# A change to a kernel

A Trainium2 kernel in raw Bass for eight cores. Each change is traced through the code before it is run; then its result is given, and at the end why.

## The reference

~~~python
import math
import jax, jax.numpy as jnp
from jax import lax
import numpy as np
D_MODEL = 1024
BATCH = 16
SEQ = 2048
DEPTH = 4
CHUNK = 64
D_MIX = D_MODEL
LRU_HEADS = 8
LRU_WIDTH = D_MIX // 2
LRU_HEAD_DIM = LRU_WIDTH // LRU_HEADS
SC_GROUPS = 8
SC_WIDTH = D_MIX - LRU_WIDTH
SC_GROUP_DIM = SC_WIDTH // SC_GROUPS
LRU_CONV = 4
SC_CONV = 3
MLP_CONV = 3
D_FF = 3 * D_MODEL
LRU_C = 8.0
IN_COLS = 2 * LRU_WIDTH + 3 * SC_WIDTH
EPS = 1e-6
kernel_name = "hybrid_rglru_shortconv_convffn_trunk"
def rms_norm(x, g):
    xf = x.astype(jnp.float32)
    y = xf * lax.rsqrt(jnp.mean(xf * xf, axis=-1, keepdims=True) + EPS)
    return (y * g.astype(jnp.float32)).astype(x.dtype)
def causal_dwconv(x, w, b=None):
    k_width = w.shape[0]
    s = x.shape[1]
    xp = jnp.pad(x, ((0, 0), (k_width - 1, 0), (0, 0)))
    y = xp[:, 0:s] * w[0]
    for k in range(1, k_width):
        y = y + xp[:, k:k + s] * w[k]
    if b is not None:
        y = y + b
    return y
def block_diag_linear(x, w, b):
    bsz, s, _ = x.shape
    h, dh, _ = w.shape
    xh = x.reshape(bsz, s, h, dh)
    y = jnp.einsum('bshd,hde->bshe', xh, w) + b
    return y.reshape(bsz, s, h * dh)
def linear_scan(a, b):
    def combine(left, right):
        a_l, b_l = left
        a_r, b_r = right
        return a_l * a_r, a_r * b_l + b_r
    _, h = lax.associative_scan(combine, (a, b), axis=1)
    return h
def rg_lru(x, w_a, b_a, w_x, b_x, lam):
    xf = x.astype(jnp.float32)
    r = jax.nn.sigmoid(block_diag_linear(xf, w_a.astype(jnp.float32), b_a.astype(jnp.float32)))
    i = jax.nn.sigmoid(block_diag_linear(xf, w_x.astype(jnp.float32), b_x.astype(jnp.float32)))
    log_a = -LRU_C * r * jax.nn.softplus(-lam.astype(jnp.float32))
    a = jnp.exp(log_a)
    mult = jnp.sqrt(jnp.clip(-jnp.expm1(2.0 * log_a), 0.0, None))
    h = linear_scan(a, mult * (i * xf))
    return h.astype(x.dtype)
def setup_inputs(seed: int = 0) -> dict:
    key = jax.random.key(seed)
    ks = jax.random.split(key, 24)
    f32 = jnp.float32
    def nrm(k, shape, fan_in):
        return jax.random.normal(k, shape, f32) * (fan_in ** -0.5)
    def gain(k, shape):
        return 1.0 + 0.05 * jax.random.normal(k, shape, f32)
    def bias(k, shape):
        return 0.01 * jax.random.normal(k, shape, f32)
    u = jax.random.uniform(ks[7], (DEPTH, LRU_WIDTH), f32, 0.9, 0.999)
    s = u ** (1.0 / LRU_C)
    lam = jnp.log(s) - jnp.log1p(-s)
    return {
        "x": jax.random.normal(ks[0], (BATCH, SEQ, D_MODEL), f32),
        "norm1_g": gain(ks[1], (DEPTH, D_MODEL)),
        "w_in": nrm(ks[2], (DEPTH, D_MODEL, IN_COLS), D_MODEL),
        "lru_conv_w": nrm(ks[3], (DEPTH, LRU_CONV, LRU_WIDTH), LRU_CONV),
        "lru_conv_b": bias(ks[4], (DEPTH, LRU_WIDTH)),
        "lru_w_a": nrm(ks[5], (DEPTH, LRU_HEADS, LRU_HEAD_DIM, LRU_HEAD_DIM), LRU_HEAD_DIM),
        "lru_b_a": bias(ks[6], (DEPTH, LRU_HEADS, LRU_HEAD_DIM)),
        "lru_w_x": nrm(ks[8], (DEPTH, LRU_HEADS, LRU_HEAD_DIM, LRU_HEAD_DIM), LRU_HEAD_DIM),
        "lru_b_x": bias(ks[9], (DEPTH, LRU_HEADS, LRU_HEAD_DIM)),
        "lru_lambda": lam,
        "sc_conv_w": nrm(ks[10], (DEPTH, SC_CONV, SC_WIDTH), SC_CONV),
        "lru_out_g": gain(ks[11], (DEPTH, LRU_WIDTH)),
        "sc_out_g": gain(ks[12], (DEPTH, SC_WIDTH)),
        "w_out": nrm(ks[13], (DEPTH, D_MIX, D_MODEL), D_MIX),
        "norm2_g": gain(ks[14], (DEPTH, D_MODEL)),
        "mlp_w_up": nrm(ks[15], (DEPTH, D_MODEL, D_FF), D_MODEL),
        "mlp_w_gate": nrm(ks[16], (DEPTH, D_MODEL, D_FF), D_MODEL),
        "mlp_conv_w": nrm(ks[17], (DEPTH, MLP_CONV, D_FF), MLP_CONV),
        "mlp_conv_b": bias(ks[18], (DEPTH, D_FF)),
        "mlp_w_down": nrm(ks[19], (DEPTH, D_FF, D_MODEL), D_FF),
        "final_g": gain(ks[20], (D_MODEL,)),
    }
def reference(x, norm1_g, w_in, lru_conv_w, lru_conv_b, lru_w_a, lru_b_a, lru_w_x, lru_b_x,
              lru_lambda, sc_conv_w, lru_out_g, sc_out_g, w_out, norm2_g, mlp_w_up, mlp_w_gate,
              mlp_conv_w, mlp_conv_b, mlp_w_down, final_g):
    h = x
    for l in range(DEPTH):
        u = rms_norm(h, norm1_g[l])
        proj = jnp.einsum('bsd,dc->bsc', u, w_in[l])
        o = 0
        lru_x = proj[..., o:o + LRU_WIDTH]; o += LRU_WIDTH
        lru_gate = proj[..., o:o + LRU_WIDTH]; o += LRU_WIDTH
        sc_b = proj[..., o:o + SC_WIDTH]; o += SC_WIDTH
        sc_c = proj[..., o:o + SC_WIDTH]; o += SC_WIDTH
        sc_v = proj[..., o:o + SC_WIDTH]
        xa = causal_dwconv(lru_x, lru_conv_w[l], lru_conv_b[l])
        ya = rg_lru(xa, lru_w_a[l], lru_b_a[l], lru_w_x[l], lru_b_x[l], lru_lambda[l])
        ya = ya * jax.nn.gelu(lru_gate, approximate=True)
        yb = sc_b * causal_dwconv(sc_c * sc_v, sc_conv_w[l])
        y = jnp.concatenate([rms_norm(ya, lru_out_g[l]), rms_norm(yb, sc_out_g[l])], axis=-1)
        h = h + jnp.einsum('bsc,cd->bsd', y, w_out[l])
        v = rms_norm(h, norm2_g[l])
        up = jnp.einsum('bsd,df->bsf', v, mlp_w_up[l])
        gate = jnp.einsum('bsd,df->bsf', v, mlp_w_gate[l])
        act = jax.nn.gelu(causal_dwconv(up, mlp_conv_w[l], mlp_conv_b[l]), approximate=True) * gate
        h = h + jnp.einsum('bsf,fd->bsd', act, mlp_w_down[l])
    return rms_norm(h, final_g)
~~~

## The kernel

This version passes the check below. Parts that the changes do not touch are left out, as marked.

~~~python
import numpy as np
from contextlib import ExitStack
import concourse.bass as bass
import concourse.mybir as mybir
from concourse.bass_utils import run_bass_kernel_spmd
F32 = mybir.dt.float32
BF16 = mybir.dt.bfloat16
AF = mybir.ActivationFunctionType
ALU = mybir.AluOpType
D = 1024
S = 2048
L = 4
NCORES = 8
SPC = 2
N = 512
NTS = S // N
KC = D // 128
NF = 24
EPS = 1e-6
SLOT = 1024
PIECE = 4 * SLOT
NPA = 7
NPM = 18
P_G1, P_CW, P_CB, P_BA, P_BX, P_LAM, P_SW, P_GA, P_GB, P_G2, P_MW, P_MB, P_FG = (
    0, 8, 24, 28, 32, 36, 40, 52, 56, 60, 68, 140, 164)
P_MD, P_M1, P_LD, P_L1, P_L2, P_SD, P_S1, NPV = 172, 220, 244, 256, 264, 268, 276, 280
SET_G = "gelu_apprx_tanh_and_others"
SET_E = "natural_log_exp_and_others"
class Eng:
    def __init__(self, name, h, sem, is_dma=False):
        self.name, self.h, self.sem, self.is_dma = name, h, sem, is_dma
        self.count = 0
        self.known = {}
        self.snaps = {}
class Buf:
    __slots__ = ("name", "w", "r", "ap")
    def __init__(self, name, ap=None):
        self.name = name
        self.ap = ap
        self.w = None
        self.r = {}
class Sched:
    def _deps(self, reads, writes):
        deps = {}
        def add(e, t):
            if e.is_dma:
                t = e.count
            if t > deps.get(e, 0):
                deps[e] = t
        for b in reads:
            if b.w is not None:
                add(*b.w)
        for b in writes:
            if b.w is not None:
                add(*b.w)
            for e, t in b.r.items():
                add(e, t)
        return deps
    def _wait(self, eng, deps):
        order = sorted(deps.items(), key=lambda it: it[0].is_dma)
        for e, t in order:
            if e is eng and eng.name == "pe":
                continue
            if t > eng.known.get(e, 0):
                eng.h.wait_ge(e.sem, t)
                self._learn(eng, e, t)
    def _learn(self, eng, e, t):
        known = eng.known
        if t > known.get(e, 0):
            known[e] = t
        for x, u in e.snaps.get(t, {}).items():
            if u > known.get(x, 0):
                known[x] = u
    def _mark(self, eng, tk, reads, writes):
        for b in reads:
            if tk > b.r.get(eng, 0):
                b.r[eng] = tk
        for b in writes:
            b.w = (eng, tk)
            b.r = {}
    def op(self, eng, reads, writes, fn):
        self._wait(eng, self._deps(reads, writes))
        ins = fn()
        eng.count += 1
        ins.then_inc(eng.sem, 1)
        eng.snaps[eng.count] = {x: u for x, u in eng.known.items() if x is not eng}
        self._mark(eng, eng.count, reads, writes)
    def dma(self, q, chan, reads, writes, fn):
        self._wait(q, self._deps(reads, writes))
        ins = fn()
        chan.count += 16
        ins.then_inc(chan.sem, 16)
        chan.snaps[chan.count] = {x: u for x, u in q.known.items() if x is not chan}
        self._mark(chan, chan.count, reads, writes)
class Pool:
    def __init__(self, name, bufs):
        self.name, self.bufs = name, bufs
        self.at = [0.0] * len(bufs)
        self.free = [True] * len(bufs)
    def best(self):
        i = None
        for k, f in enumerate(self.free):
            if f and (i is None or self.at[k] < self.at[i]):
                i = k
        return i
class Val:
    __slots__ = ("pool", "slot", "buf", "last_w", "since", "left", "end")
    def __init__(self, pool=None, buf=None):
        self.pool, self.buf = pool, buf
        self.slot = None
        self.last_w = None
        self.since = []
        self.left = 0
        self.end = 0.0
    @property
    def ap(self):
        return self.buf.ap
class Task:
    __slots__ = ("eng", "occ", "lat", "uses", "outs", "fn", "aset", "lane", "seq", "npred", "succ", "ready",
                 "start", "xfer", "tail")
class Graph:
    def __init__(self):
        self.tasks = []
    def add(self, eng, cost, uses, outs, fn, aset=None, lane=0, xfer=0.0, after=(), behind=None):
        t = Task()
        t.eng, (t.occ, t.lat) = eng, cost
        t.uses, t.outs, t.fn, t.aset, t.lane = uses, outs, fn, aset, lane
        t.seq = len(self.tasks)
        t.succ, t.npred, t.ready, t.xfer, t.tail = [], 0, 0.0, xfer, []
        if behind is not None:
            behind.tail.append(t)
            t.npred += 1
        preds = {}
        for v in uses:
            if v.last_w is not None:
                preds[v.last_w.seq] = v.last_w
        for v in outs:
            if v.last_w is not None:
                preds[v.last_w.seq] = v.last_w
            for r in v.since:
                preds[r.seq] = r
        for p in after:
            preds[p.seq] = p
        preds.pop(t.seq, None)
        for p in preds.values():
            p.succ.append(t)
            t.npred += 1
        for v in uses:
            v.since.append(t)
        for v in outs:
            v.last_w = t
            v.since = []
        for v in set(uses) | set(outs):
            v.left += 1
        self.tasks.append(t)
        return t
TABLE = 1.3
HOLD = 6.0
MARGIN = {0: 0.4, 1: 0.25}
def arrange(graph):
    engines = ("pe", "act", "dve", "pool", "sp")
    ready = {e: [] for e in engines}
    free = {e: 0.0 for e in engines}
# ... lines 164 to 170 left out
    def begin(t):
        at = t.ready
        if t.eng == "pe":
            at += MARGIN[t.lane]
        for v in t.outs:
            if v.pool is not None and v.slot is None:
                i = v.pool.best()
                if i is None:
                    return None
                if v.pool.at[i] > at:
                    at = v.pool.at[i]
        return at
# ... lines 183 to 207 left out
    while left:
# ... lines 209 to 247 left out
        for s in t.succ:
# ... lines 249 to 252 left out
            if s.npred == 0:
                ready[s.eng].append(s)
                touched.add(s.eng)
        for s in t.tail:
            if at > s.ready:
                s.ready = at
            s.npred -= 1
            if s.npred == 0:
                ready[s.eng].append(s)
                touched.add(s.eng)
        for x in touched:
            picks[x] = choose(x)
    graph.span = max(free.values())
    graph.busy = busy
    return order
C_MM = 0.2165
A_PS, A_PSB, A_PSS, A_SB, A_SBB, A_TINY = (0.50, 0.68), (0.59, 0.77), (0.68, 0.86), (0.54, 0.72), (0.71, 0.89), (0.18, 0.34)
G_TT = (1.2, 1.4)
FIRST = "dve"
HOW = ("dve", "dve", "dve")
V_TT, V_ST, V_SCAN, V_TINY = (0.61, 0.78), (0.67, 0.84), (1.20, 1.38), (0.11, 0.26)
def build_nc():
    nc = bass.Bass("TRN2", target_bir_lowering=False)
    es = ExitStack()
    def dram(name, shape, dt=F32, kind="ExternalInput"):
        return nc.dram_tensor(name, shape, dt, kind=kind).ap()
    xT = dram("xT", [SPC, D, S])
    pvec = dram("pvec", [128, L, NPV])
    bdw = dram("bdw", [128, L * 1024])
    w_a = dram("w_a", [L, NPA, 128, PIECE])
    w_m = dram("w_m", [L, NPM, 128, PIECE])
    yT = dram("yT", [SPC, D, S], kind="ExternalOutput")
    ca = dram("ca", [L, NPA, 128, PIECE], BF16, "Internal")
    cm = dram("cm", [L, NPM, 128, PIECE], BF16, "Internal")
    def sb(name, shape, dt=F32):
        return es.enter_context(nc.sbuf_tensor(name, shape, dt))
    def sem(name):
        return es.enter_context(nc.semaphore(name))
    eng = {
        "pe": Eng("pe", nc.tensor, sem("s_pe")),
        "act": Eng("act", nc.scalar, sem("s_act")),
        "dve": Eng("dve", nc.vector, sem("s_dve")),
        "pool": Eng("pool", nc.gpsimd, sem("s_pool")),
        "sp": Eng("sp", nc.sync, sem("s_sp")),
    }
    sc = Sched()
    def chan(name):
        return Eng(name, None, sem("c_" + name), is_dma=True)
    NTA, NTM, NRM, NRA = 13, 4, 5, 3
    h_sb = [sb(f"h{s}", [128, KC, N]) for s in range(SPC)]
    v_sb = [sb(f"v{s}", [128, KC, N], BF16) for s in range(SPC)]
    act_sb = sb("actb", [128, NF, N], BF16)
    yy_sb = sb("yy", [128, KC, N], BF16)
# ... lines 306 to 327 left out
    ps_t = [es.enter_context(nc.psum_tensor(f"ps{i}", [128, N], F32)) for i in range(8)]
    def pool(name, tiles):
        return Pool(name, [Buf(f"{name}{i}", t) for i, t in enumerate(tiles)])
# ... lines 331 to 333 left out
    p_rm, p_ra = pool("rm", rm_sb), pool("ra", ra_sb)
    def fixed(name):
        return Val(buf=Buf(name))
    hv = [[fixed(f"h{s}_{k}") for k in range(KC)] for s in range(SPC)]
    vv = [[fixed(f"v{s}_{k}") for k in range(KC)] for s in range(SPC)]
    av = [fixed(f"a{f}") for f in range(NF)]
    yv = [fixed(f"y{k}") for k in range(KC)]
    v_tlu = [[fixed(f"tlu{s}_{f}") for f in range(NF)] for s in range(SPC)]
    v_tll = [[fixed(f"tll{s}_{j}") for j in range(4)] for s in range(SPC)]
    v_tlc = [[fixed(f"tlc{s}_{j}") for j in range(4)] for s in range(SPC)]
    v_cru = [[fixed(f"cru{s}_{l}") for l in range(L)] for s in range(SPC)]
    v_crl = [[fixed(f"crl{s}_{l}") for l in range(L)] for s in range(SPC)]
    v_crc = [[fixed(f"crc{s}_{l}") for l in range(L)] for s in range(SPC)]
    v_sth = [[[fixed(f"sth{s}_{l}_{j}") for j in range(4)] for l in range(L)] for s in range(SPC)]
    v_scr, v_pv, v_der, v_tmp, v_cst, v_ones = (fixed(n) for n in
                                               ("scr", "pv", "der", "tmp", "cst", "ones"))
    v_bd = [fixed(f"bd{l}") for l in range(L)]
    v_ca = [[fixed(f"ca{l}_{p}") for p in range(NPA)] for l in range(L)]
    v_cm = [[fixed(f"cm{l}_{p}") for p in range(NPM)] for l in range(L)]
    c_pv, c_bd = chan("pv"), [chan(f"bd{l}") for l in range(L)]
    c_x = [[chan(f"x{s}_{k}") for k in range(KC)] for s in range(SPC)]
    c_rm, c_sm = [chan(f"rm{i}") for i in range(NRM)], [chan(f"sm{i}") for i in range(NRM)]
    c_rf = [chan(f"rf{i}") for i in range(NRM)]
    c_ru = [chan(f"ru{i}") for i in range(NRA)]
    c_ra, c_sa = [chan(f"ra{i}") for i in range(NRA)], [chan(f"sa{i}") for i in range(NRA)]
    c_out = [chan(f"out{i}") for i in range(NTA)]
    g = Graph()
    def bufs(vals):
        return [v.buf for v in vals]
    def op(e, cost, reads, writes, fn, aset=None, lane=0):
        def go():
            sc.op(eng[e], bufs(reads), bufs(writes), fn)
        return g.add(e, cost, reads, writes, go, aset, lane)
    def mm(n, reads, bank, pairs, lane, start=True, stop=True, after=()):
        def go():
            pe = eng["pe"]
            sc._wait(pe, sc._deps(bufs(reads), [bank.buf]))
            ins = None
            for i, (lhsT, rhs) in enumerate(pairs()):
                ins = nc.tensor.matmul(bank.ap[:, :], lhsT, rhs, start=(start and i == 0),
                                       stop=(stop and i == n - 1))
            pe.count += 1
            ins.then_inc(pe.sem, 1)
            pe.snaps[pe.count] = {x: u for x, u in pe.known.items() if x is not pe}
            sc._mark(pe, pe.count, bufs(reads), [bank.buf])
        occ = n * C_MM
        g.add("pe", (occ, occ + 0.25), reads, [bank], go, None, lane, 0.0, after)
    def dma(q, ch, reads, writes, fn, xfer, lane=0, behind=None):
        def go():
            sc.dma(eng[q], ch(), bufs(reads), bufs(writes), fn)
        return g.add(q, (0.55, 0.6) if q == "pool" else (0.08, 0.1), reads, writes, go, None, lane, xfer, (), behind)
    def pcol(l, c):
        return pv_sb[:, l, c:c + 1]
    def dcol(l, i, j):
        return der_sb[:, l, i, j:j + 1]
    vec, sca, ten = nc.vector, nc.scalar, nc.tensor
    def stt(reads, writes, out, in0, scalar, in1, op0=ALU.mult, op1=ALU.add, lane=0, cost=V_ST):
        op("dve", cost, reads, writes, lambda: vec.scalar_tensor_tensor(
            out=out(), in0=in0(), scalar=scalar, in1=in1(), op0=op0, op1=op1), None, lane)
    def tt(reads, writes, out, in0, in1, alu, lane=0, cost=V_TT):
        return op("dve", cost, reads, writes, lambda: vec.tensor_tensor(out=out(), in0=in0(), in1=in1(), op=alu), None, lane)
    def act(reads, writes, out, in_, func, cost, aset=None, lane=0, bias=None, scale=None):
        kw = {}
        if bias is not None:
            kw["bias"] = bias
        if scale is not None:
            kw["scale"] = scale
        op("act", cost, reads, writes, lambda: sca.activation(out=out(), in_=in_(), func=func, **kw), aset, lane)
    dma("sp", lambda: c_pv, [], [v_pv], lambda: nc.sync.dma_start(out=pv_sb[:, :, :], in_=pvec), 1.0)
    def load_x(s, t, held=()):
        for k in range(KC):
            dma("sp", lambda k=k: c_x[s][k], list(held), [hv[s][k]], lambda k=k: nc.sync.dma_start(
                out=h_sb[s][:, k, :], in_=xT[s, k * 128:(k + 1) * 128, t * N:(t + 1) * N]), 0.9)
# ... lines 407 to 411 left out
    lam = pv_sb[:, :, P_LAM:P_LAM + 4]
    op("act", A_TINY, [v_pv], [v_tmp], lambda: sca.activation(
        out=tmp_sb[:, :, :], in_=lam, func=AF.Exp, scale=-1.0), SET_E)
    op("act", A_TINY, [v_tmp, v_cst], [v_tmp], lambda: sca.activation(
        out=tmp_sb[:, :, :], in_=tmp_sb[:, :, :], func=AF.Ln, bias=cst_sb[:, 1:2], scale=1.0), SET_E)
    for idx, col in ((0, P_BA), (1, P_BX)):
        op("dve", V_TINY, [v_pv], [v_der], lambda idx=idx, col=col: vec.tensor_scalar(
            out=der_sb[:, :, idx, :], in0=pv_sb[:, :, col:col + 4], scalar1=0.5, scalar2=None, op0=ALU.mult))
    for idx, mul in ((2, 4.0), (3, -4.0)):
        op("dve", V_TINY, [v_tmp], [v_der], lambda idx=idx, mul=mul: vec.tensor_scalar(
            out=der_sb[:, :, idx, :], in0=tmp_sb[:, :, :], scalar1=mul, scalar2=None, op0=ALU.mult))
    def halves(ap):
        return ap.rearrange("p (a b) -> p a b", b=2048)
    def load_bd(l, held):
        dma("pool", lambda: c_bd[l], held, [v_bd[l]], lambda: nc.gpsimd.dma_start(
            out=bd_sb[:, l, :, :, :].rearrange("p g j c -> p (g j c)"), in_=bdw[:, l * 1024:(l + 1) * 1024]), 1.8)
    last = {}
    def ring(first, l, count, pl, src, cache, vc, cl, cs, lane, cf):
        out = []
        for p in range(count):
            if first:
                early = lane == 0 and l == 0
                pool_, land, keep = (p_rm, c_rf, c_sm) if early and p >= NRA else (pl, cf, cs)
                v = Val(pool=pool_)
                behind = last.get("first" if l == 0 else pl)
                held = [hv[0][5]] if early and p == 0 else []
                d = dma("pool", lambda v=v, land=land: land[v.slot], held, [v], lambda v=v, p=p: nc.gpsimd.dma_start(
                    out=halves(v.ap[:, :]), in_=halves(src[l, p])), 6.2, lane, behind)
                last[pl] = last["first"] = d
                if lane == 0 and p == 0:
                    load_bd(l, [])
                if early and p == NRA:
                    load_x(1, 0, [v])
                dma("sp", lambda v=v, keep=keep: keep[v.slot], [v], [vc[l][p]], lambda v=v, p=p: nc.sync.dma_start(
                    out=cache[l, p], in_=v.ap[:, :]), 3.2, lane)
            else:
                v = Val(pool=pl)
                behind = last.get(pl)
                last[pl] = dma("sp", lambda v=v: cl[v.slot], [vc[l][p]], [v], lambda v=v, p=p: nc.sync.dma_start(
                    out=v.ap[:, :], in_=cache[l, p]), 3.2, lane, behind)
            out.append(v)
        return out
    def wslot(pieces, i, c):
        v = pieces[i // 4]
        o = (i % 4) * SLOT + c * 128
        return v.ap[:, o:o + 128]
    def stats(srcs, scale, lane=0, how="pool"):
        n = len(srcs)
        e, cost_add = ((nc.gpsimd, G_TT) if how == "pool" else (nc.vector, V_TT))
        acc = Val(pool=p_ac) if how != "pe" else None
        bank = Val(pool=p_ps) if how == "pe" else None
        prev = None
        for i, (sv, ap, cost) in enumerate(srcs):
            q = Val(pool=p_sq)
            act([sv], [q], lambda q=q: q.ap[:, :], lambda ap=ap: ap, AF.Square, cost, None, lane)
            if how == "pe":
                mm(1, [v_ones, q], bank, lambda q=q: [(ones_sb[:, :], q.ap[:, :])], lane, i == 0, i == n - 1)
                continue
            if i == 0:
                prev = q
                continue
            out = acc if i < n - 1 else Val(pool=p_sq)
            op(how, cost_add, [prev, q], [out], lambda a=prev, b=q, o=out: e.tensor_tensor(
                out=o.ap[:, :], in0=a.ap[:, :], in1=b.ap[:, :], op=ALU.add), None, lane)
            prev = out
        if how != "pe":
            bank = Val(pool=p_ps)
            mm(1, [v_ones, prev], bank, lambda: [(ones_sb[:, :], prev.ap[:, :])], lane)
        rs = Val(pool=p_ta)
        act([bank, v_cst], [rs], lambda: rs.ap[:, :], lambda: bank.ap[:, :], AF.Ln, A_PSB, SET_E, lane,
            bias=cst_sb[:, 0:1], scale=scale)
        act([rs], [rs], lambda: rs.ap[:, :], lambda: rs.ap[:, :], AF.Exp, A_SB, SET_E, lane, scale=-0.5)
        return rs
    def norm_h(s, l, gcol, how):
        rs = stats([(hv[s][k], h_sb[s][:, k, :], A_SB) for k in range(KC)], 1.0 / D, how=how)
        for k in range(KC):
            stt([hv[s][k], rs, v_pv], [vv[s][k]], lambda k=k: v_sb[s][:, k, :], lambda k=k: h_sb[s][:, k, :],
                pcol(l, gcol + k), lambda: rs.ap[:, :], ALU.mult, ALU.mult)
    done = []
    def phase_a(s, t, l):
        first = s == 0 and t == 0
        w = ring(first, l, NPA, p_ra, w_a, ca, v_ca, c_ra, c_sa, 0, c_ru)
        norm_h(s, l, P_G1, ("pe" if l == 0 else HOW[0]) if t == 0 else HOW[0])
        def proj(j, blk):
            bank = Val(pool=p_ps)
            i = j * 5 + blk
            mm(KC, [w[i // 4]] + vv[s], bank,
                lambda: [(wslot(w, i, k), v_sb[s][:, k, :]) for k in range(KC)], 0, after=window)
            return bank
        for j in range(4):
            window = done[-2] if len(done) > 1 else ()
            bl = proj(j, 0)
            x = Val(pool=p_ta)
            if t < NTS - 1:
                act([bl], [v_tll[s][j]], lambda j=j: tl_lx[s][:, j, :], lambda bl=bl: bl.ap[:, N - 3:N], AF.Copy, A_TINY)
            act([bl, v_pv], [x], lambda x=x: x.ap[:, :], lambda bl=bl: bl.ap[:, :], AF.Identity, A_PSS,
                bias=pcol(l, P_CB + j), scale=pcol(l, P_CW + j * 4 + 3))
            for k in (2, 1, 0):
# ... lines 510 to 573 left out
        if t < NTS - 1:
            def small(reads, writes, out, in0, in1, alu):
                tt(reads, writes, lambda: out, lambda: in0, lambda: in1, alu, cost=V_TINY)
            tl, cr = tl_lx[s], cr_lx[s][:, l, :, :]
            small(v_tll[s] + [v_pv], [v_crl[s][l]], cr, tl[:, :, :],
                  pv_sb[:, l, P_LD:P_LD + 12].rearrange("p (j c) -> p j c", c=3), ALU.mult)
            s8 = scr[:, 0:8].rearrange("p (j c) -> p j c", c=2)
            small(v_tll[s] + [v_pv], [v_scr], s8, tl[:, :, 1:3],
                  pv_sb[:, l, P_L1:P_L1 + 8].rearrange("p (j c) -> p j c", c=2), ALU.mult)
            small([v_scr], [v_crl[s][l]], cr[:, :, 0:2], cr[:, :, 0:2], s8, ALU.add)
            s4 = scr[:, 8:12].rearrange("p (j c) -> p j c", c=1)
            small(v_tll[s] + [v_pv], [v_scr], s4, tl[:, :, 2:3],
                  pv_sb[:, l, P_L2:P_L2 + 4].rearrange("p (j c) -> p j c", c=1), ALU.mult)
            small([v_scr], [v_crl[s][l]], cr[:, :, 0:1], cr[:, :, 0:1], s4, ALU.add)
            tl, cr = tl_cv[s], cr_cv[s][:, l, :, :]
            small(v_tlc[s] + [v_pv], [v_crc[s][l]], cr, tl[:, :, :],
                  pv_sb[:, l, P_SD:P_SD + 8].rearrange("p (j c) -> p j c", c=2), ALU.mult)
            small(v_tlc[s] + [v_pv], [v_scr], s4, tl[:, :, 1:2],
                  pv_sb[:, l, P_S1:P_S1 + 4].rearrange("p (j c) -> p j c", c=1), ALU.mult)
            small([v_scr], [v_crc[s][l]], cr[:, :, 0:1], cr[:, :, 0:1], s4, ALU.add)
        for grp, gcol in ((1, P_GB), (0, P_GA)):
            rs = stats([(yv[grp * 4 + j], yy_sb[:, grp * 4 + j, :], A_SB) for j in range(4)], 1.0 / 512, how=FIRST if first else HOW[1])
            for j in range(4):
                k = grp * 4 + j
                stt([yv[k], rs, v_pv], [yv[k]], lambda k=k: yy_sb[:, k, :], lambda k=k: yy_sb[:, k, :],
                    pcol(l, gcol + j), lambda rs=rs: rs.ap[:, :], ALU.mult, ALU.mult)
        for oc in range(KC):
            bank = Val(pool=p_ps)
            i = 20 + oc
            mm(KC, [w[i // 4]] + yv, bank, lambda i=i: [(wslot(w, i, k), yy_sb[:, k, :]) for k in range(KC)], 0)
            tt([bank, hv[s][oc]], [hv[s][oc]], lambda oc=oc: h_sb[s][:, oc, :], lambda oc=oc: h_sb[s][:, oc, :],
               lambda bank=bank: bank.ap[:, :], ALU.add)
        norm_h(s, l, P_G2, FIRST if first else HOW[2])
    def phase_m(s, t, l):
        first = s == 0 and t == 0
        w = ring(first, l, NPM, p_rm, w_m, cm, v_cm, c_rm, c_sm, 1, c_rf)
        gates = {}
        def up(f, which):
            bank = Val(pool=p_ps)
            i = 2 * f + which
            mm(KC, [w[i // 4]] + vv[s], bank,
                lambda: [(wslot(w, i, k), v_sb[s][:, k, :]) for k in range(KC)], 1)
            return bank
        def pre(f):
            b = up(f, 0)
            a = Val(pool=p_tm)
            if t < NTS - 1:
                act([b], [v_tlu[s][f]], lambda: tl_up[s][:, f, :], lambda: b.ap[:, N - 2:N], AF.Copy, A_TINY, lane=1)
            act([b, v_pv], [a], lambda: a.ap[:, :], lambda: b.ap[:, :], AF.Identity, A_PSS, lane=1,
                bias=pcol(l, P_MB + f), scale=pcol(l, P_MW + f * 3 + 2))
            for k in (1, 0):
                o = 2 - k
                stt([b, a, v_pv], [a], lambda o=o: a.ap[:, o:N], lambda o=o: b.ap[:, 0:N - o],
                    pcol(l, P_MW + f * 3 + k), lambda o=o: a.ap[:, o:N], lane=1)
            if t > 0:
                tt([a, v_cru[s][l]], [a], lambda: a.ap[:, 0:2], lambda: a.ap[:, 0:2],
                   lambda: cr_up[s][:, l, f, :], ALU.add, lane=1, cost=V_TINY)
            act([a], [a], lambda: a.ap[:, :], lambda: a.ap[:, :], AF.Gelu_apprx_tanh, A_SB, SET_G, lane=1)
            return a
        def post(f, a):
            b = up(f, 1)
            tt([a, b], [av[f]], lambda: act_sb[:, f, :], lambda: a.ap[:, :], lambda: b.ap[:, :], ALU.mult, lane=1)
        held = {}
        for f in range(NF):
            held[f] = pre(f)
            if f > 0:
                post(f - 1, held[f - 1])
        post(NF - 1, held[NF - 1])
        if t < NTS - 1:
            tl, cr = tl_up[s], cr_up[s][:, l, :, :]
            tt(v_tlu[s] + [v_pv], [v_cru[s][l]], lambda: cr, lambda: tl[:, :, :],
               lambda: pv_sb[:, l, P_MD:P_MD + 48].rearrange("p (f c) -> p f c", c=2), ALU.mult, lane=1, cost=V_TINY)
            s24 = scr[:, 0:NF].rearrange("p (f c) -> p f c", c=1)
            tt(v_tlu[s] + [v_pv], [v_scr], lambda: s24, lambda: tl[:, :, 1:2],
               lambda: pv_sb[:, l, P_M1:P_M1 + 24].rearrange("p (f c) -> p f c", c=1), ALU.mult, lane=1, cost=V_TINY)
            tt([v_scr], [v_cru[s][l]], lambda: cr[:, :, 0:1], lambda: cr[:, :, 0:1], lambda: s24, ALU.add, lane=1,
               cost=V_TINY)
        for oc in range(KC):
            bank = Val(pool=p_ps)
            for lo, hi in ((0, 16), (16, 24)):
                sl = sorted({(48 + oc * 3 + f // 8) // 4 for f in range(lo, hi)})
                mm(hi - lo, [w[i] for i in sl] + av[lo:hi], bank, lambda lo=lo, hi=hi, oc=oc: [
                    (wslot(w, 48 + oc * 3 + f // 8, f % 8), act_sb[:, f, :]) for f in range(lo, hi)],
                    1, lo == 0, hi == NF)
            tt([bank, hv[s][oc]], [hv[s][oc]], lambda oc=oc: h_sb[s][:, oc, :], lambda oc=oc: h_sb[s][:, oc, :],
               lambda bank=bank: bank.ap[:, :], ALU.add, lane=1)
    def final(s, t):
        alone = s == 1 and t == NTS - 1
        if alone:
            op("act", A_TINY, [v_cst], [v_tmp], lambda: sca.activation(
                out=tmp_sb[:, 0, 0:1], in_=cst_sb[:, 1:2], func=AF.Exp), SET_E)
        rs = stats([(hv[s][k], h_sb[s][:, k, :], A_SB) for k in range(KC)], 1.0 / D, how="pe" if alone else HOW[0])
        for k in range(KC):
            o = Val(pool=p_ta)
            if alone:
                act([hv[s][k], v_pv], [o], lambda o=o: o.ap[:, :], lambda k=k: h_sb[s][:, k, :], AF.Copy, A_SBB,
                    scale=pcol(0, P_FG + k))
                e = ("dve", nc.vector, V_TT) if k % 3 else ("pool", nc.gpsimd, (1.25, 1.45))
                op(e[0], e[2], [o, rs], [o], lambda o=o, e=e: e[1].tensor_tensor(
                    out=o.ap[:, :], in0=o.ap[:, :], in1=rs.ap[:, :], op=ALU.mult))
            else:
                stt([hv[s][k], rs, v_pv], [o], lambda o=o: o.ap[:, :], lambda k=k: h_sb[s][:, k, :],
                    pcol(0, P_FG + k), lambda: rs.ap[:, :], ALU.mult, ALU.mult)
            dma("sp", lambda o=o: c_out[o.slot], [o], [], lambda o=o, k=k: nc.sync.dma_start(
                out=yT[s, k * 128:(k + 1) * 128, t * N:(t + 1) * N], in_=o.ap[:, :]), 0.9)
        if t < NTS - 1:
            load_x(s, t + 1)
    for t in range(NTS):
        for l in range(L):
            phase_a(0, t, l)
            if l > 0 or t > 0:
                phase_m(1, t if l > 0 else t - 1, (l - 1) % L)
                if l == 0:
                    final(1, t - 1)
            phase_a(1, t, l)
            phase_m(0, t, l)
            if l == L - 1:
                final(0, t)
    phase_m(1, NTS - 1, L - 1)
    final(1, NTS - 1)
    order = arrange(g)
    for t in order:
        if isinstance(t, str):
            sca.preload_act_table_set(t)
        else:
            t.fn()
    for c in c_out:
        if c.count:
            nc.sync.wait_ge(c.sem, c.count)
    es.close()
    nc_graph.append((g, order))
    return nc
nc_graph = []
def pack_params(inp):
    pv = np.zeros((128, L, NPV), np.float32)
    def ch(v, n):
        return np.ascontiguousarray(v.reshape(n, 128).T)
    for l in range(L):
# ... lines 712 to 744 left out
BLK_OFFS = (0, 512, 1536, 2048, 1024)
# ... lines 746 to 765 left out
    def pieces(x, n):
        return np.ascontiguousarray(x.reshape(L, n, 4, 128, 1024).transpose(0, 1, 3, 2, 4)).reshape(L, n, 128, PIECE)
# ... lines 768 to 775 left out
_NC_CACHE = {}
# ... lines 777 to 797 left out
~~~

## The check

Each version is built for the chip and then run in the instruction-level simulator with its race detector on. The run must end, and the outputs must be finite and agree with the reference within bounds. A version can fail by a data race, a semaphore race, a deadlock, NaN or inf, wrong values, a read of memory that it has not written, or a refusal by the build. The simulator fills memory that was never written with NaN and refuses most reads of bytes that still belong to an earlier tile.

## Change 1, to the kernel above

~~~diff
--- before.py
+++ after.py
@@ -14,6 +14,7 @@
 SPC = 2
 N = 512
 NTS = S // N
+PAIR = 2
 KC = D // 128
 NF = 24
 EPS = 1e-6
@@ -30,6 +31,7 @@
     def __init__(self, name, h, sem, is_dma=False):
         self.name, self.h, self.sem, self.is_dma = name, h, sem, is_dma
         self.count = 0
+        self.ordered = False
         self.known = {}
         self.snaps = {}
 class Buf:
@@ -43,7 +45,7 @@
     def _deps(self, reads, writes):
         deps = {}
         def add(e, t):
-            if e.is_dma:
+            if e.is_dma and not e.ordered:
                 t = e.count
             if t > deps.get(e, 0):
                 deps[e] = t
@@ -85,8 +87,8 @@
         ins.then_inc(eng.sem, 1)
         eng.snaps[eng.count] = {x: u for x, u in eng.known.items() if x is not eng}
         self._mark(eng, eng.count, reads, writes)
-    def dma(self, q, chan, reads, writes, fn):
-        self._wait(q, self._deps(reads, writes))
+    def dma(self, q, chan, reads, writes, fn, pace=()):
+        self._wait(q, self._deps(list(reads) + list(pace), writes))
         ins = fn()
         chan.count += 16
         ins.then_inc(chan.sem, 16)
@@ -121,14 +123,14 @@
 class Graph:
     def __init__(self):
         self.tasks = []
-    def add(self, eng, cost, uses, outs, fn, aset=None, lane=0, xfer=0.0, after=(), behind=None):
+    def add(self, eng, cost, uses, outs, fn, aset=None, lane=0, xfer=0.0, after=(), behind=(), pace=()):
         t = Task()
         t.eng, (t.occ, t.lat) = eng, cost
         t.uses, t.outs, t.fn, t.aset, t.lane = uses, outs, fn, aset, lane
         t.seq = len(self.tasks)
         t.succ, t.npred, t.ready, t.xfer, t.tail = [], 0, 0.0, xfer, []
-        if behind is not None:
-            behind.tail.append(t)
+        for b in {id(x): x for x in behind if x is not None}.values():
+            b.tail.append(t)
             t.npred += 1
         preds = {}
         for v in uses:
@@ -141,6 +143,9 @@
                 preds[r.seq] = r
         for p in after:
             preds[p.seq] = p
+        for v in pace:
+            if v.last_w is not None:
+                preds[v.last_w.seq] = v.last_w
         preds.pop(t.seq, None)
         for p in preds.values():
             p.succ.append(t)
@@ -268,7 +273,6 @@
 C_MM = 0.2165
 A_PS, A_PSB, A_PSS, A_SB, A_SBB, A_TINY = (0.50, 0.68), (0.59, 0.77), (0.68, 0.86), (0.54, 0.72), (0.71, 0.89), (0.18, 0.34)
 G_TT = (1.2, 1.4)
-FIRST = "dve"
 HOW = ("dve", "dve", "dve")
 V_TT, V_ST, V_SCAN, V_TINY = (0.61, 0.78), (0.67, 0.84), (1.20, 1.38), (0.11, 0.26)
 def build_nc():
@@ -284,6 +288,7 @@
     yT = dram("yT", [SPC, D, S], kind="ExternalOutput")
     ca = dram("ca", [L, NPA, 128, PIECE], BF16, "Internal")
     cm = dram("cm", [L, NPM, 128, PIECE], BF16, "Internal")
+    hs = dram("hs", [SPC, PAIR, D, N], F32, "Internal")
     def sb(name, shape, dt=F32):
         return es.enter_context(nc.sbuf_tensor(name, shape, dt))
     def sem(name):
@@ -350,6 +355,12 @@
     v_bd = [fixed(f"bd{l}") for l in range(L)]
     v_ca = [[fixed(f"ca{l}_{p}") for p in range(NPA)] for l in range(L)]
     v_cm = [[fixed(f"cm{l}_{p}") for p in range(NPM)] for l in range(L)]
+    v_hs = [[[fixed(f"hs{s}_{t}_{k}") for k in range(KC)] for t in range(PAIR)] for s in range(SPC)]
+    v_turn = [fixed(f"turn{i}") for i in range(2)]
+    c_hs = [[chan(f"hs{s}_{k}") for k in range(KC)] for s in range(SPC)]
+    c_bg = [chan(f"bg{i}") for i in range(2)]
+    for c in c_bg:
+        c.ordered = True
     c_pv, c_bd = chan("pv"), [chan(f"bd{l}") for l in range(L)]
     c_x = [[chan(f"x{s}_{k}") for k in range(KC)] for s in range(SPC)]
     c_rm, c_sm = [chan(f"rm{i}") for i in range(NRM)], [chan(f"sm{i}") for i in range(NRM)]
@@ -378,10 +389,10 @@
             sc._mark(pe, pe.count, bufs(reads), [bank.buf])
         occ = n * C_MM
         g.add("pe", (occ, occ + 0.25), reads, [bank], go, None, lane, 0.0, after)
-    def dma(q, ch, reads, writes, fn, xfer, lane=0, behind=None):
+    def dma(q, ch, reads, writes, fn, xfer, lane=0, behind=(), pace=()):
         def go():
-            sc.dma(eng[q], ch(), bufs(reads), bufs(writes), fn)
-        return g.add(q, (0.55, 0.6) if q == "pool" else (0.08, 0.1), reads, writes, go, None, lane, xfer, (), behind)
+            sc.dma(eng[q], ch(), bufs(reads), bufs(writes), fn, bufs(pace))
+        return g.add(q, (0.55, 0.6) if q == "pool" else (0.08, 0.1), reads, writes, go, None, lane, xfer, (), behind, pace)
     def pcol(l, c):
         return pv_sb[:, l, c:c + 1]
     def dcol(l, i, j):
@@ -426,31 +437,45 @@
         dma("pool", lambda: c_bd[l], held, [v_bd[l]], lambda: nc.gpsimd.dma_start(
             out=bd_sb[:, l, :, :, :].rearrange("p g j c -> p (g j c)"), in_=bdw[:, l * 1024:(l + 1) * 1024]), 1.8)
     last = {}
-    def ring(first, l, count, pl, src, cache, vc, cl, cs, lane, cf):
+    def ring(k, l, count, pl, src, cache, vc, cl, cs, lane, cf):
         out = []
         for p in range(count):
-            if first:
-                early = lane == 0 and l == 0
+            early = lane == 0 and k == 0
+            fresh = early or (lane == 1 and k < 3 and p < (NPM, 12, 6)[k])
+            kept = early or (lane == 1 and p >= (12, 6, 0)[k]) if fresh else False
+            if fresh:
                 pool_, land, keep = (p_rm, c_rf, c_sm) if early and p >= NRA else (pl, cf, cs)
                 v = Val(pool=pool_)
-                behind = last.get("first" if l == 0 else pl)
                 held = [hv[0][5]] if early and p == 0 else []
-                d = dma("pool", lambda v=v, land=land: land[v.slot], held, [v], lambda v=v, p=p: nc.gpsimd.dma_start(
-                    out=halves(v.ap[:, :]), in_=halves(src[l, p])), 6.2, lane, behind)
+                d = dma("pool", lambda v=v, land=land: land[v.slot], [], [v], lambda v=v, p=p: nc.gpsimd.dma_start(
+                    out=halves(v.ap[:, :]), in_=halves(src[l, p])), 6.2, lane, (last.get("first"), last.get(pool_)), held)
+                last[pool_] = d
                 last[pl] = last["first"] = d
-                if lane == 0 and p == 0:
+                if early and p == 0:
                     load_bd(l, [])
                 if early and p == NRA:
                     load_x(1, 0, [v])
-                dma("sp", lambda v=v, keep=keep: keep[v.slot], [v], [vc[l][p]], lambda v=v, p=p: nc.sync.dma_start(
-                    out=cache[l, p], in_=v.ap[:, :]), 3.2, lane)
+                if kept:
+                    dma("sp", lambda v=v, keep=keep: keep[v.slot], [v], [vc[l][p]], lambda v=v, p=p: nc.sync.dma_start(
+                        out=cache[l, p], in_=v.ap[:, :]), 3.2, lane)
             else:
                 v = Val(pool=pl)
                 behind = last.get(pl)
                 last[pl] = dma("sp", lambda v=v: cl[v.slot], [vc[l][p]], [v], lambda v=v, p=p: nc.sync.dma_start(
-                    out=v.ap[:, :], in_=cache[l, p]), 3.2, lane, behind)
+                    out=v.ap[:, :], in_=cache[l, p]), 3.2, lane, (behind,))
             out.append(v)
         return out
+    todo = [(l, src, cache, vc, p) for l in range(1, L)
+            for src, cache, vc, n in ((w_a, ca, v_ca, NPA), (w_m, cm, v_cm, NPM)) for p in range(n)]
+    def convert(pace):
+        if not todo:
+            return
+        l, src, cache, vc, p = todo.pop(0)
+        i = len(todo) % 2
+        last["first"] = dma("pool", lambda: c_bg[i], [], [vc[l][p], v_turn[i]], lambda: nc.gpsimd.dma_start(
+            out=halves(cache[l, p]), in_=halves(src[l, p])), 6.2, 1, (last["first"],), pace)
+        if p == 0 and src is w_a:
+            load_bd(l, [])
     def wslot(pieces, i, c):
         v = pieces[i // 4]
         o = (i % 4) * SLOT + c * 128
@@ -488,10 +513,9 @@
             stt([hv[s][k], rs, v_pv], [vv[s][k]], lambda k=k: v_sb[s][:, k, :], lambda k=k: h_sb[s][:, k, :],
                 pcol(l, gcol + k), lambda: rs.ap[:, :], ALU.mult, ALU.mult)
     done = []
-    def phase_a(s, t, l):
-        first = s == 0 and t == 0
-        w = ring(first, l, NPA, p_ra, w_a, ca, v_ca, c_ra, c_sa, 0, c_ru)
-        norm_h(s, l, P_G1, ("pe" if l == 0 else HOW[0]) if t == 0 else HOW[0])
+    def phase_a(k, s, t, l):
+        w = ring(k, l, NPA, p_ra, w_a, ca, v_ca, c_ra, c_sa, 0, c_ru)
+        norm_h(s, l, P_G1, "pe" if k < 2 else HOW[0])
         def proj(j, blk):
             bank = Val(pool=p_ps)
             i = j * 5 + blk
@@ -592,7 +616,7 @@
                   pv_sb[:, l, P_S1:P_S1 + 4].rearrange("p (j c) -> p j c", c=1), ALU.mult)
             small([v_scr], [v_crc[s][l]], cr[:, :, 0:1], cr[:, :, 0:1], s4, ALU.add)
         for grp, gcol in ((1, P_GB), (0, P_GA)):
-            rs = stats([(yv[grp * 4 + j], yy_sb[:, grp * 4 + j, :], A_SB) for j in range(4)], 1.0 / 512, how=FIRST if first else HOW[1])
+            rs = stats([(yv[grp * 4 + j], yy_sb[:, grp * 4 + j, :], A_SB) for j in range(4)], 1.0 / 512, how=HOW[1])
             for j in range(4):
                 k = grp * 4 + j
                 stt([yv[k], rs, v_pv], [yv[k]], lambda k=k: yy_sb[:, k, :], lambda k=k: yy_sb[:, k, :],
@@ -603,10 +627,9 @@
             mm(KC, [w[i // 4]] + yv, bank, lambda i=i: [(wslot(w, i, k), yy_sb[:, k, :]) for k in range(KC)], 0)
             tt([bank, hv[s][oc]], [hv[s][oc]], lambda oc=oc: h_sb[s][:, oc, :], lambda oc=oc: h_sb[s][:, oc, :],
                lambda bank=bank: bank.ap[:, :], ALU.add)
-        norm_h(s, l, P_G2, FIRST if first else HOW[2])
-    def phase_m(s, t, l):
-        first = s == 0 and t == 0
-        w = ring(first, l, NPM, p_rm, w_m, cm, v_cm, c_rm, c_sm, 1, c_rf)
+        norm_h(s, l, P_G2, HOW[2])
+    def phase_m(k, s, t, l):
+        w = ring(k, l, NPM, p_rm, w_m, cm, v_cm, c_rm, c_sm, 1, c_rf)
         gates = {}
         def up(f, which):
             bank = Val(pool=p_ps)
@@ -638,6 +661,8 @@
             held[f] = pre(f)
             if f > 0:
                 post(f - 1, held[f - 1])
+                if k > 1 and f % (2 if k < 4 else 3) == 1:
+                    convert([av[f - 1]])
         post(NF - 1, held[NF - 1])
         if t < NTS - 1:
             tl, cr = tl_up[s], cr_up[s][:, l, :, :]
@@ -660,7 +685,7 @@
     def final(s, t):
         alone = s == 1 and t == NTS - 1
         if alone:
-            op("act", A_TINY, [v_cst], [v_tmp], lambda: sca.activation(
+            op("act", A_TINY, [v_cst, av[NF - 1]], [v_tmp], lambda: sca.activation(
                 out=tmp_sb[:, 0, 0:1], in_=cst_sb[:, 1:2], func=AF.Exp), SET_E)
         rs = stats([(hv[s][k], h_sb[s][:, k, :], A_SB) for k in range(KC)], 1.0 / D, how="pe" if alone else HOW[0])
         for k in range(KC):
@@ -668,29 +693,39 @@
             if alone:
                 act([hv[s][k], v_pv], [o], lambda o=o: o.ap[:, :], lambda k=k: h_sb[s][:, k, :], AF.Copy, A_SBB,
                     scale=pcol(0, P_FG + k))
-                e = ("dve", nc.vector, V_TT) if k % 3 else ("pool", nc.gpsimd, (1.25, 1.45))
-                op(e[0], e[2], [o, rs], [o], lambda o=o, e=e: e[1].tensor_tensor(
-                    out=o.ap[:, :], in0=o.ap[:, :], in1=rs.ap[:, :], op=ALU.mult))
+                tt([o, rs], [o], lambda o=o: o.ap[:, :], lambda o=o: o.ap[:, :], lambda: rs.ap[:, :], ALU.mult)
             else:
                 stt([hv[s][k], rs, v_pv], [o], lambda o=o: o.ap[:, :], lambda k=k: h_sb[s][:, k, :],
                     pcol(0, P_FG + k), lambda: rs.ap[:, :], ALU.mult, ALU.mult)
             dma("sp", lambda o=o: c_out[o.slot], [o], [], lambda o=o, k=k: nc.sync.dma_start(
                 out=yT[s, k * 128:(k + 1) * 128, t * N:(t + 1) * N], in_=o.ap[:, :]), 0.9)
-        if t < NTS - 1:
-            load_x(s, t + 1)
-    for t in range(NTS):
-        for l in range(L):
-            phase_a(0, t, l)
-            if l > 0 or t > 0:
-                phase_m(1, t if l > 0 else t - 1, (l - 1) % L)
-                if l == 0:
-                    final(1, t - 1)
-            phase_a(1, t, l)
-            phase_m(0, t, l)
-            if l == L - 1:
-                final(0, t)
-    phase_m(1, NTS - 1, L - 1)
-    final(1, NTS - 1)
+    steps = [(s, t, l) for l in range(L) for t in range(PAIR) for s in range(SPC)]
+    steps += [(s, t, l) for t in range(PAIR, NTS) for l in range(L) for s in range(SPC)]
+    def swap(k):
+        s, t, l = steps[k]
+        if l == L - 1:
+            final(s, t)
+        if k + 2 >= len(steps):
+            return
+        _, t2, l2 = steps[k + 2]
+        if (t2, l2) == (t, l + 1):
+            return
+        if l < L - 1:
+            for c in range(KC):
+                dma("sp", lambda c=c: c_hs[s][c], [hv[s][c]], [v_hs[s][t][c]], lambda c=c: nc.sync.dma_start(
+                    out=hs[s, t, c * 128:(c + 1) * 128, :], in_=h_sb[s][:, c, :]), 0.9)
+        if l2 == 0:
+            load_x(s, t2)
+            return
+        for c in range(KC):
+            dma("sp", lambda c=c: c_x[s][c], [v_hs[s][t2][c]], [hv[s][c]], lambda c=c: nc.sync.dma_start(
+                out=h_sb[s][:, c, :], in_=hs[s, t2, c * 128:(c + 1) * 128, :]), 0.9)
+    for k in range(len(steps) + 1):
+        if k < len(steps):
+            phase_a(k, *steps[k])
+        if k > 0:
+            phase_m(k - 1, *steps[k - 1])
+            swap(k - 1)
     order = arrange(g)
     for t in order:
         if isinstance(t, str):
~~~

### Trace

1. Hunks in order.
- `PAIR = 2`: new step order constant.
- `Eng.ordered`, `_deps`: a DMA channel may be waited at its own tick instead of `e.count`.
- `Sched.dma(..., pace)`, `Graph.add(..., behind=(), pace=())`: extra waits and edges on the last writer of a value.
- `FIRST` removed.
- `hs` [2, 2, 1024, 512] F32 Internal DRAM, with `v_hs`, `v_turn`, `c_hs`, `c_bg` (ordered).
- `ring(k, ...)`: `fresh` and `kept` now depend on k, lane and p.
- `todo`, `convert`: DRAM to DRAM cast of `w_a`/`w_m` into `ca`/`cm` for layers 1 to 3, on the gpsimd queue.
- `phase_a(k, ...)`, `phase_m(k, ...)`: `convert([av[f - 1]])` is called inside the f loop.
- `final`: the pool multiply becomes a vector one, and the preload op also reads `av[NF - 1]`.
- `steps`, `swap`, new driver loop: h is stored to `hs` and reloaded.

2. Ordered channels. Could `if e.is_dma and not e.ordered` allow a wait for 16 to be met by a later DMA's engines? Each `convert` writes `v_turn[i]`, whose `w` is the previous DMA on `c_bg[i]`. `_deps` therefore makes gpsimd wait for that DMA's full count before it issues the next one. DMA n+1 on the channel cannot add until DMA n has contributed its 16. The value t is unambiguous, closed by `[vc[l][p], v_turn[i]]`. The Trainium skill's DMA page warns about two DMAs in flight sharing one semaphore; here only one is in flight per channel.

3. Legality of the convert DMA. F32 to BF16 is a cast, which the skill allows from GpSimd only, and `nc.gpsimd.dma_start` is used. Both sides are [128, 2, 2048] through `halves`. No SBUF slot is needed.

4. Steps by hand. With l outermost: k=0 (s0,t0,l0), k=1 (s1,t0,l0), k=2 (s0,t1,l0), k=3 (s1,t1,l0), k=4 (s0,t0,l1), and so on to k=15. After that t=2 and t=3 run over the layers, giving 32 steps. The driver adds `phase_a(k)` and then `phase_m(k-1)` with `swap(k-1)`.

5. `swap`. k=0: k+2 is (0,1,0), so `hs[0,0]` is stored and `load_x(0,1)` runs. k=2: k+2 is (0,0,1), so `hs[0,1]` is stored and `hs[0,0]` loaded. k=12 (0,0,3): final, no store, load `hs[0,1]`, last stored at k=10 (0,1,2). k=14: final, k+2 is (0,2,0), load_x. k=16: `(t2, l2) == (t, l + 1)`, return. Each load has `v_hs[s][t2][c]` as a read and `hv[s][c]` as a write, so it waits for the store that filled it and for the store that reads h. Every `hs` read has a prior writer.

6. Carries. `cr_up[s][:, l]`, `v_cru[s][l]` and the sth values are indexed by s and l. For each (s, l), t still rises 0, 1, 2, 3, so the new order keeps the state. The middle lines of phase_a are left out and not changed.

7. Layer 0 pieces. Lane 0: k=0 is `early`, all 7 kept, and k=1 on reads `ca[0]`. Lane 1: k=0 fresh for p 0 to 17, kept for p 12 to 17. k=1: fresh p 0 to 11, kept 6 to 11, cached 12 to 17. k=2: fresh p 0 to 5, all kept, cached 6 to 17. k=3 reads all 18. Each cached piece is written before its first read.

8. Layers 1 to 3 depend wholly on `convert`, since `fresh` is false for k >= 3 and for lane 0 beyond k=0. `todo` holds, for l=1, seven w_a items (0 to 6), then eighteen w_m items (7 to 24); l=2 is 25 to 49; l=3 is 50 to 74. Total 75. Does each item get popped before the graph adds its first reader?

9. Count the pops. The condition is `k > 1 and f % (2 if k < 4 else 3) == 1`, inside `if f > 0`, f from 0 to 23. For k=2: f = 1, 3, ..., 23, that is 12 pops (items 0 to 11). For k=3: 12 more (items 12 to 23). For k=0 and k=1: none. From k=4: f = 1, 4, ..., 22, 8 pops each.

10. Readers for l=1. `phase_a(4)` is added after `phase_m(2)`: items 0 to 6 are popped, and `load_bd(1, [])` came with item 0. Fine. `phase_m(4)` is added after `phase_m(3)`: 24 pops have occurred, items 0 to 23, which is cm[1] pieces 0 to 16. Item 24, `cm[1, 17]`, is not popped. Its pop comes at f=1 of `phase_m(4)` itself, but `w = ring(k, l, NPM, ...)` is that function's first line.

11. What the graph does with it. In `ring` with k=4, p=17, the else branch adds a sync DMA with uses `[vc[l][p]]`. `v_cm[1][17].last_w` is None, so `Graph.add` gives no edge to a writer, and it appends the read to `since`. The later `convert` has `v_cm[1][17]` in `outs`, so `for r in v.since` makes the convert a successor of the read. The order is thus forced on any schedule: read first, write afterwards. `arrange` is partly left out, but the edge does not depend on it.

12. Could the bytes have been written otherwise? `cm` is `"Internal"`. Its other writer is the `kept` store, which for lane 1 needs k < 3, and those steps have l=0. So `cache[1, 17]` has no writer before this read. Is the piece used? In the down loop, `(48 + oc * 3 + f // 8) // 4` reaches 71 // 4 = 17 for oc=7, and i = 68 to 71 all fall in piece 17. Matmuls read it into banks added to h, so NaN fill would spread to the outputs as well.

13. Race or hang from the same place? The read precedes the convert, and the convert waits on the read's channel through `b.r`, so no unordered pair arises. The read of piece 17 needs a `p_rm` slot freed by phase_m(4)'s own matmuls, none of which need converts. No cycle.

14. Later layers. `phase_a(8)` needs items to 31; 48 are popped by m(6). `phase_m(8)` needs 50; 24+32=56 are popped. `phase_a(12)` needs 57, and all 75 are popped by then. Only item 24 falls short, by one.

15. `final`: `tt([o, rs], [o], ...)` is an SBUF vector multiply in place, legal. The added read of `av[NF - 1]` only delays the preload.

16. Weighing. The ordered channels, the swaps and the carries close. The certain fault is the sync DMA reading `cm[1, 17]` in step k=4, before any instruction has written it: 24 conversions against the 25 needed. It is met at that load, before any NaN reaches a matmul or an output. The forecast is a failure by a read of never-written memory, with NaN as the next most likely report of the same fault.

Verdict before the run: it reads memory that it has not written, or goes out of bounds (chance of passing: 4 in 100).

### Result

The version produced NaN or inf.

~~~text
NonfiniteError: cm has 524288 nan elements, 100%
~~~

## Trying a fix

Steps 9 to 12 found it. The 524288 NaN elements are 128 * 4096, one whole piece, which fits `cm[1, 17]`, item 24, against 24 pops. A repair must add its conversion before `phase_m(4)` calls `ring`; one extra `convert` at the end of k=3's f loop does so.

~~~diff
--- before.py
+++ after.py
@@ -665,4 +665,6 @@
                     convert([av[f - 1]])
         post(NF - 1, held[NF - 1])
+        if k == 3:
+            convert([av[NF - 1]])
         if t < NTS - 1:
             tl, cr = tl_up[s], cr_up[s][:, l, :, :]
~~~

With 25 pops by the end of `phase_m(3)`, the load of `cm[1, 17]` gets an edge and a semaphore wait on its conversion. Later counts hold: 49 pops before `phase_a(8)` against 32, 57 before `phase_m(8)` against 50, and all 75 before `phase_a(12)`. `c_bg` still alternates. The new dependence ends at `av[23]` of k=3, so no cycle is visible. A second fault in later, so far unreached steps remains the main risk. Chance of passing: 86 in 100.

The patched version passed the check.

The passing run confirms that the twenty-fifth conversion was the missing one. The patch cures the fault: `ring` at k=4 now finds a writer for every piece, and no overlap or part of the change is given up. The patched version was not run on a chip. The extra `convert` waits for `av[23]` of k=3, the last value of that loop. The later pop counts in the forecast recount correctly.

## Why change 1 failed

The rule is the code's own write-before-read order: a value's writer has to be added to the graph before its reader. `Graph.add` draws an edge to a writer only through `last_w`; a writer added later becomes a successor through `since`. The earlier kernel was protected because its first pass landed every piece from `src` and stored it to the cache, so later loads found a writer. A chip would be harmed too: piece 17 holds down-projection weights, and the load would bring in whatever bytes DRAM held (not run).

The trace in hindsight. The cause was forecast rightly, the form of the report less so. Steps 9 to 12 decided it. Step 16 ranked a read of never-written memory above NaN; the check reported that read as a `NonfiniteError` on `cm`.

Step 13 is false in "none of which need converts": the `phase_m(4)` matmuls before the slot frees use `cm[1]` pieces written by converts, all among items 7 to 23. Those items are popped at k=2 and k=3, so no cycle follows.

Step 5 is too wide where it says that each load waits for "the store that reads h". At k=12 and k=13 `swap` stores nothing, and the load of `hs` waits instead for the reads of h in `final`, which `hv[s][c]` also records. The h tile is still protected.

Step 6 leaned on left-out `phase_a` lines. The patched version's pass supports the swaps, the carries and the ordered channels in the simulator only.

To carry over. When cache writes are spread over earlier loop steps, count the writes issued before each reader is registered and compare with the highest item it needs. A dependency graph built in program order turns a late writer into a successor of the read and raises no error.
